# A change to a kernel

A Trainium2 kernel in Tile. Each change is traced through the code before it is run; then its result is given, and at the end why.

## The inputs

From the reference program:

~~~python
D_MODEL = 1024
BATCH = 1
SEQ = 256
DEPTH = 1
GRID_W = 64
CTX_LEN = 256
HGRN_HEADS = 4
HGRN_DK = 128
HGRN_DV = 128
HGRN_W = HGRN_HEADS * HGRN_DK
GLA_HEADS = 4
GLA_DK = 64
GLA_DV = 128
GLA_WK = GLA_HEADS * GLA_DK
GLA_WV = GLA_HEADS * GLA_DV
GLA_GATE_RANK = 16
GLA_GATE_NORMALIZER = 16.0
CHUNK = 64
IN_SIZES = (HGRN_W, HGRN_W, HGRN_W, HGRN_W, HGRN_W,
            GLA_WK, GLA_WK, GLA_WV, GLA_GATE_RANK, GLA_GATE_RANK, GLA_WV,
            D_MODEL, D_MODEL)
IN_DIM = sum(IN_SIZES)
N_EXPERTS = 32
TOP_K = 4
D_EXPERT = 1024
SWIGLU_LIMIT = 7.0
SWIGLU_ALPHA = 1.702
MOE_BLOCK = 256
NORM_EPS = 1e-6
kernel_name = "hybrid_hgrn2_gla_moe_prefix_dit"
_drawn_inputs = setup_inputs
def setup_inputs(seed: int = 0) -> dict:
    key = jax.random.key(seed)
    ks = jax.random.split(key, 27)
    nrm = lambda k, shape, s: jax.random.normal(k, shape, jnp.float32) * s
    gain = lambda k, shape: 1.0 + 0.02 * jax.random.normal(k, shape, jnp.float32)
    D, E, F = D_MODEL, N_EXPERTS, D_EXPERT
    return {
        "x": nrm(ks[0], (BATCH, SEQ, D), 1.0),
        "c": nrm(ks[1], (BATCH, D), 1.0),
        "ctx": nrm(ks[2], (BATCH, CTX_LEN, D), 1.0),
        "c_ctx": nrm(ks[3], (D,), 1.0),
        "w_ada": nrm(ks[4], (DEPTH, D, 6 * D), 0.5 * D ** -0.5),
        "b_ada": nrm(ks[5], (DEPTH, 6 * D), 0.01),
        "g_pre_mix": gain(ks[6], (DEPTH, D)),
        "g_post_mix": gain(ks[7], (DEPTH, D)),
        "g_pre_ffn": gain(ks[8], (DEPTH, D)),
        "g_post_ffn": gain(ks[9], (DEPTH, D)),
        "w_in": nrm(ks[10], (DEPTH, D, IN_DIM), D ** -0.5),
        "hgrn_lb": nrm(ks[11], (DEPTH + 1, 2, HGRN_W), 0.1),
        "hgrn_norm_w": gain(ks[12], (DEPTH, HGRN_DV)),
        "gla_gk_w2": nrm(ks[13], (DEPTH, 2, GLA_GATE_RANK, GLA_WK), GLA_GATE_RANK ** -0.5),
        "gla_gk_b": nrm(ks[14], (DEPTH, 2, GLA_WK), 0.1),
        "gla_norm_w": gain(ks[15], (DEPTH, GLA_DV)),
        "w_up_a": nrm(ks[16], (DEPTH, HGRN_W, D), HGRN_W ** -0.5),
        "w_up_b": nrm(ks[17], (DEPTH, GLA_WV, D), GLA_WV ** -0.5),
        "w_o": nrm(ks[18], (DEPTH, D, D), D ** -0.5),
        "w_router": nrm(ks[19], (DEPTH, D, E), D ** -0.5),
        "b_router": nrm(ks[20], (DEPTH, E), 0.01),
        "w_gate": nrm(ks[21], (DEPTH, E, D, F), D ** -0.5),
        "b_gate": nrm(ks[22], (DEPTH, E, F), 0.01),
        "w_up": nrm(ks[23], (DEPTH, E, D, F), D ** -0.5),
        "b_up": nrm(ks[24], (DEPTH, E, F), 0.01),
        "w_down": nrm(ks[25], (DEPTH, E, F, D), F ** -0.5),
        "b_down": nrm(ks[26], (DEPTH, E, D), 0.01),
    }
def setup_inputs(seed=0):
    import zlib
    import numpy as np
    out = dict(_drawn_inputs(seed))
    spreads = {}
    factors = {'g_post_mix': 4.354,
     'g_post_ffn': 8.0,
     'hgrn_norm_w': 7.767,
     'gla_norm_w': 4.674,
     'b_router': 2.9,
     'b_gate': 8.0,
     'b_up': 8.0,
     'b_down': 8.0}
    for name, (base, spread) in spreads.items():
        noise = np.random.default_rng([zlib.crc32(name.encode()), seed]).standard_normal(out[name].shape)
        drawn = base * np.exp(spread * noise) if base else spread * noise
        out[name] = __import__('jax').numpy.asarray(drawn.astype(out[name].dtype))
    for name, factor in factors.items():
        out[name] = (out[name] * factor).astype(out[name].dtype)
    return out
~~~

## The kernel

This version passes the check below. Parts that the changes do not touch are left out, as marked.

~~~python
from contextlib import ExitStack
import concourse.bass as bass
import concourse.tile as tile
from concourse import mybir
from concourse.masks import make_identity
from concourse._compat import with_exitstack
F32 = mybir.dt.float32
F32R = mybir.dt.float32r
I32 = mybir.dt.int32
BF16 = mybir.dt.bfloat16
U32 = mybir.dt.uint32
AF = mybir.ActivationFunctionType
ALU = mybir.AluOpType
AX = mybir.AxisListType
ENG = mybir.EngineType
PSUM = bass.MemoryType.PSUM
P = 128
D = 1024
KT = D // P
L = 256
T = 512
NB = T // P
EPS = 1e-6
NE = 32
SLOTS = 64
BASE = 32
NG = 2
UNIT = 2048
URGENT = 2000
RING_A = 4
RING_B = 8
RING_C = 4
RING_X = 2
RING_D = 3
REST = 12
ROWS_ACT = 4
BLOCKS = (0, 2, 1, 3)
C_ZB, C_IA, C_OGA, C_QB, C_VB, C_R, C_OGB, C_MGA, C_MGB = (
# ... lines 39 to 48 left out
):
    nc = tc.nc
    dbg = dbg or (lambda name, ap: None)
    def bcast_row(ap, n):
        return bass.AP(tensor=ap.tensor, offset=ap.offset, ap=[[0, P], [1, n]])
    def mm(o, a, b, start, stop):
        nc.tensor.matmul(o, lhsT=a, rhs=b, start=start, stop=stop, skip_group_check=True)
    def mm3(o, a, b, start, stop):
        mm(o, a[0], b[0], start, False)
        mm(o, a[0], b[1], False, False)
        mm(o, a[1], b[0], False, stop)
    def tr(o, i, n=P):
        nc.tensor.transpose(o, i, ident[:n, :n])
    const = ctx.enter_context(tc.tile_pool(name="const", bufs=1, side="left"))
    rings = [ctx.enter_context(tc.tile_pool(name="ring_a", bufs=RING_A, side="left"))]
    slots = [0] * RING_A
    scan_ctx = ExitStack()
    scan = scan_ctx.enter_context(tc.tile_pool(name="scan", bufs=1, side="left"))
    mix_ctx, mid_ctx = ExitStack(), ExitStack()
    mix = mix_ctx.enter_context(tc.tile_pool(name="mix", bufs=1, side="right"))
    mid = mid_ctx.enter_context(tc.tile_pool(name="mid", bufs=1, side="right"))
    ps_ctx = ExitStack()
    pb = ps_ctx.enter_context(tc.tile_pool(name="pb", bufs=3, space=PSUM))
    px = ps_ctx.enter_context(tc.tile_pool(name="px", bufs=2, space=PSUM))
    psc = ps_ctx.enter_context(tc.tile_pool(name="psc", bufs=1, space=PSUM))
    po = ps_ctx.enter_context(tc.tile_pool(name="po", bufs=2, space=PSUM))
# ... lines 75 to 77 left out
    def cols(key, w, c0, n=256):
        stream.append((key, w[:, c0:c0 + n].rearrange("(kt p) n -> p kt n", p=P)))
    def rows_(key, w, k0, n):
        stream.append((key, w[k0 * P:(k0 + n) * P, :].rearrange("(kt p) n -> p kt n", p=P)))
    def load_more():
        while at["load"] < min(at["done"] + len(slots), len(stream)):
            key, src = stream[at["load"]]
            pool = rings[slots[at["turn"] % len(slots)]]
            at["turn"] += 1
            t = pool.tile([P, UNIT], F32, name="wt")
            v = t.rearrange("p (k n) -> p k n", k=src.shape[1])
            nc.sync.dma_start(v, src)
            loaded[key] = v
            at["load"] += 1
    def ring(name, n):
        return ctx.enter_context(tc.tile_pool(name=name, bufs=n, side="left", reuse_waits="tile"))
    def grow(pool, n):
        rings.append(pool)
        slots[:] = [len(rings) - 1] * n + slots[at["turn"] % len(slots):] + slots[:at["turn"] % len(slots)]
        at["turn"] = 0
    def take(key, hold=False):
        assert stream[at["take"]][0] == key, (stream[at["take"]][0], key)
        if not hold:
            at["done"] = at["take"]
        load_more()
        at["take"] += 1
        return loaded.pop(key)
    def both(name, w, c0):
        for h in range(2):
            cols(f"{name}{h}", w, c0 + 256 * h)
    def ada_col(j, h):
        cols(f"ada{j}{h}", w_ada[0], 512 * j + 256 * h)
    later = [(j, h) for j in (6, 7, 8, 9, 4, 5, 10, 11) for h in range(2)]
    spread = {}
    def unit(name, h, w, c0, ada=0):
        cols(f"{name}{h}", w, c0 + 256 * h)
        spread[f"{name}{h}"] = [later.pop(0) for _ in range(min(ada, len(later)))]
        for j, i in spread[f"{name}{h}"]:
            ada_col(j, i)
# ... lines 117 to 130 left out
    def expert_units(nm, e):
        w = {"g": w_gate, "u": w_up, "d": w_down}[nm]
        for k in range(4):
            if nm == "d" and e == NE - 1:
                cols(f"{nm}{e}{k}", w[0, e], 256 * BLOCKS[k])
            else:
                rows_(f"{nm}{e}{k}", w[0, e], 2 * k, 2)
# ... lines 138 to 146 left out
    x_sb = mid.tile([P, 2, D], F32, name="v_a")
    ctx_sb = mid.tile([P, 2, D], F32, name="v_b")
# ... lines 149 to 151 left out
    rows = scan.tile([116, P], F32, name="rows")
# ... lines 153 to 158 left out
    ident = const.tile([P, P], F32, name="ident")
    make_identity(nc, ident)
    ones = scan.tile([P, P], F32, name="ones")
    nc.vector.memset(ones, 1.0)
    half = const.tile([P, 8], F32, name="half")
    nc.vector.memset(half, -0.5)
    mask_f = scan.tile([P, P], F32, name="mask_f")
    mask_b = scan.tile([P, P], F32, name="mask_b")
# ... lines 167 to 170 left out
    iota_s = const.tile([P, SLOTS], F32, name="iota_s")
    nc.gpsimd.iota(iota_s, pattern=[[1, SLOTS]], base=0, channel_multiplier=0,
                   allow_small_or_imprecise_dtypes=True)
    iota_e = iota_s[:, :NE]
    ones_h = const.tile([P, P], BF16, name="ones_h")
    nc.vector.memset(ones_h, 1.0)
    before_h = const.tile([P, P], BF16, name="before_h")
    nc.gpsimd.affine_select(out=before_h, in_=ones_h, pattern=[[1, P]], compare_op=ALU.is_ge, fill=0.0,
                            base=-1, channel_multiplier=-1)
    sel2 = const.tile([P, 2], F32, name="sel2")
# ... lines 181 to 183 left out
    rmask = scan.tile([P, T], F32, name="rmask")
    nc.vector.memset(rmask, 1.0)
    nc.vector.memset(rmask.rearrange("p (b t) -> p b t", t=P)[:, :, 0:1], 0.0)
    pm = [scan.tile([P, 4, P], F32, name=f"pm{d}") for d in range(2)]
    for d in range(2):
        nc.gpsimd.memset(pm[d], 0.0)
    def rsqrt_mean(dst, ss, n):
        nc.vector.tensor_scalar(dst, ss, 1.0 / n, EPS, op0=ALU.mult, op1=ALU.add)
        nc.gpsimd.tensor_tensor(dst, dst, half[:, :dst.shape[1]], op=ALU.pow)
    par_ps = px.tile([P, 4, P], F32, name="px")
    tr(par_ps[:, 0, 0:116], rows, 116)
    par = const.tile([P, 116], F32, name="par")
# ... lines 196 to 199 left out
    cst = scan.tile([P, KT, 32], F32, name="cst")
    nc.gpsimd.memset(cst, 0.0)
    csig = scan.tile([P, 16], F32, name="csig")
    nc.scalar.activation(csig, c_t, AF.Exp, scale=-1.0)
# ... lines 204 to 208 left out
    c_silu = const.tile([P, KT], F32, name="c_silu")
    nc.vector.tensor_copy(c_silu, cst[:, :, 0])
    one = const.tile([P, 1], F32, name="one")
    nc.vector.memset(one, 1.0)
    xn_t = [scan.tile([P, KT // 2, T], F32, name=nm) for nm in ("lf", "cum")]
    for i in range(4):
        src = (x_sb if i < 2 else ctx_sb)[:, i % 2]
        xn = scan.tile([P, D], F32, name=("kt20", "kt21", "qt0", "qt1")[i])
        ss = scan.tile([P, 1], F32, name="ss", bufs=4)
        nc.scalar.activation(scan.tile([P, D], F32, name=f"sp{i % 2}"), src, AF.Square, accum_out=ss)
        rs = scan.tile([P, 1], F32, name="rs", bufs=4)
        rsqrt_mean(rs, ss, D)
        nc.vector.tensor_scalar(xn, src, rs, None, op0=ALU.mult)
        for g in range(2):
            pt = px.tile([P, 4, P], F32, name="px")
# ... lines 224 to 230 left out
    mod = const.tile([P, 48, 2], F32, name="mod")
    def ada_rows(j, h):
        w = take(f"ada{j}{h}")
        ps = px.tile([P, 512], F32, name="px")
        for k in range(KT):
            g = 32 * (k % 4)
            mm(ps[g:g + 32, 0:256], cst[:, k, :], w[:, k, :], k < 4, k >= 4)
        ar = mix.tile([P, 256], F32, name="ar", bufs=2)
        nc.scalar.copy(ar, ps[:, 0:256])
        return ar
    def ada_cols(j, h):
        ar = ada_rows(j, h)
        pc = px.tile([P, 4, P], F32, name="px")
        for cc in range(2):
            mm(pc[:, cc, 0:2], ar[:, cc * P:(cc + 1) * P], sel2, True, True)
        s = slice(4 * j + 2 * h, 4 * j + 2 * h + 2)
        nc.vector.tensor_tensor(mod[:, s, :], pc[:, 0:2, 0:2], bada_t[:, s].unsqueeze(2).to_broadcast([P, 2, 2]),
                                op=ALU.add)
    def gate_gain(i):
        gc = const.tile([P, KT], F32, name="gc", bufs=2)
        nc.vector.tensor_mul(gc, mod[:, 16 + 24 * i:24 + 24 * i, 0], gains[:, i])
        return gc
    def gate_rows(gc, ps, dst, halves=(0, 1)):
        for g in halves:
            pg = ps()
            for k in range(4):
                mm(pg[:, k * P:(k + 1) * P], gc[:, 4 * g + k:4 * g + k + 1].to_broadcast([P, P]), ident, True, True)
            nc.scalar.copy(dst[:, g * 512:(g + 1) * 512], pg)
    unfinished = []
    def finish_ada():
        while unfinished:
            j, h, part = unfinished.pop(0)
            pc = px.tile([P, 4, P], F32, name="px")
            for cc in range(2):
                mm(pc[:, 0, cc:cc + 1], part[:, cc * P:(cc + 1) * P], one, True, True)
            s = slice(4 * j + 2 * h, 4 * j + 2 * h + 2)
            nc.vector.tensor_add(mod[:, s, 0], pc[:, 0, 0:2], bada_t[:, s])
    def between(key):
        finish_ada()
        for j, h in spread[key]:
            w = take(f"ada{j}{h}")
            part = mix.tile([P, 256], F32, name="ar", bufs=2)
            nc.vector.tensor_scalar(part, w[:, 0], c_silu[:, 0:1], None, op0=ALU.mult)
            for k in range(1, KT):
                nc.vector.scalar_tensor_tensor(part, w[:, k], c_silu[:, k:k + 1], part, op0=ALU.mult, op1=ALU.add)
            unfinished.append((j, h, part))
    def split(src):
        kk, n = src.shape[1:]
        pairs = []
        with tc.high_priority(offset=URGENT):
            for k0 in range(0, kk, kk // 2):
                hi, lo = (mix.tile([P, kk // 2, n], F32R, name=nm, bufs=3) for nm in ("whi", "wlo"))
                s = src[:, k0:k0 + kk // 2]
                nc.scalar.copy(hi, s)
                nc.vector.tensor_sub(lo, s, hi.bitcast(F32))
                pairs += [(hi[:, k], lo[:, k]) for k in range(kk // 2)]
        return pairs
    a1 = scan.tile([P, KT, 2], F32, name="a1")
    h_hi = [(mix, mid)[s].tile([P, KT, L], F32R, name=f"h_hi{s}") for s in range(2)]
    h_lo = [(mix, mid)[s].tile([P, KT, L], F32R, name=f"h_lo{s}") for s in range(2)]
    acc_z = [pb.tile([P, 512], F32, name="pb") for _ in range(3)] + [psc.tile([P, 512], F32, name="psc")]
    acc_q = [po.tile([P, 512], F32, name="po") for _ in range(2)]
    def ada_next(i):
        for j in (i // 2, 2 + i // 2):
            ada_cols(j, i % 2)
# ... lines 296 to 321 left out
    lmax = scan.tile([P, 8], F32, name="lmax")
    nc.vector.tensor_max(lmax, lbv[:, 0], lbv[:, 1])
    lexp = scan.tile([P, 2, 8], F32, name="lexp")
    nc.vector.tensor_sub(lexp, lbv, lmax.unsqueeze(1).to_broadcast([P, 2, 8]))
    nc.scalar.activation(lexp, lexp, AF.Exp)
    lsum = scan.tile([P, 8], F32, name="lsum")
    nc.vector.tensor_add(lsum, lexp[:, 0], lexp[:, 1])
    nc.vector.reciprocal(lsum, lsum)
    lb = scan.tile([P, 8], F32, name="lb")
    oml = scan.tile([P, 8], F32, name="oml")
    nc.vector.tensor_mul(lb, lexp[:, 0], lsum)
    nc.vector.tensor_scalar(oml, lb, -1.0, 1.0, op0=ALU.mult, op1=ALU.add)
    def proj_t(key, both_streams, evac):
        w = split(take(key))
        n = 2 if both_streams else 1
        for m in range(2):
            ps = pb.tile([P, 512], F32, name="pb")
# ... lines 339 to 346 left out
    def proj_m(key, ntok, evac):
        w = split(take(key))
        for t in range(ntok):
            ps = pb.tile([P, 512], F32, name="pb")
            o = ps[:, :256]
            s = slice((t % 2) * P, (t % 2 + 1) * P)
            for k in range(KT):
                mm3(o, (h_hi[t // 2][:, k, s], h_lo[t // 2][:, k, s]), w[k], k == 0, k == KT - 1)
            with tc.high_priority(offset=URGENT):
                evac(t, o)
        between(key)
    def decays(d, lf, n, kt, kk, q_t, esc, kscale):
        cum = scan.tile([P, 4, T], F32, name="cum")
# ... lines 360 to 368 left out
        tot = scan.tile([P, 4, NB], F32, name="tot")[:, :n]
        ref = scan.tile([P, 4, NB], F32, name="ref")[:, :n]
        wx = scan.tile([P, 3, n], F32, name="wx")
# ... lines 372 to 394 left out
        qt = scan.tile([P, n, L], F32, name=f"qt{d}" if n == 4 else "qt2")
        nc.scalar.activation(qt, cum[:, :n, 0:L], AF.Exp, scale=-esc)
        nc.scalar.activation(cum[:, :n], cum[:, :n], AF.Exp, scale=esc)
        ws = scan.tile([P, 3, n], F32, name=f"ws{n}{d}")
        nc.scalar.activation(ws, wx, AF.Exp, scale=esc)
# ... lines 400 to 408 left out
        qz = scan.tile([P, 2, 2, L], F32, name=("q_a", "qz1")[d])
# ... lines 410 to 414 left out
    q_a = scan.tile([P, 4, L], F32, name="q_a")
    br_a = []
    for d in range(2):
        sp = scan.tile([P, 4, T], F32, name=f"sp{d}")
        lf = scan.tile([P, 4, T], F32, name="lf")
        def evac_z(g, o):
            nc.scalar.activation(sp[:, g], o, AF.Sigmoid, scale=-1.0)
            nc.scalar.activation(lf[:, g], o, AF.Sigmoid)
# ... lines 423 to 436 left out
    v_a = mid.tile([P, NB, 512], F32, name="v_a")
    for h in range(2):
        proj_m(f"ia{h}", NB, lambda t, o: nc.scalar.copy(v_a[:, t, h * 256:(h + 1) * 256], o))
    def states(br, n, v):
        gw = 4 // n
        m = P // gw
        res = []
        for d in range(2):
            kt, _, ws = br[d]
            first, second = (0, 1) if d == 0 else (1, 0)
            def keys_t(b):
                pt = px.tile([P, 4, P], F32, name="px")
                for g in range(n):
                    tr(pt[:, g], kt[:, g, b * P:(b + 1) * P])
                ks = scan.tile([P, 4, P], F32, name="ks", bufs=2)
                nc.scalar.copy(ks[:, :n], pt[:, :n])
                return ks
            def outer(blocks):
                kss = [keys_t(b) for b in blocks]
                p_ = px.tile([P, 4, P], F32, name="px")
                for g in range(n):
                    for i, b in enumerate(blocks):
                        for hh in range(gw):
                            hs = slice(m * hh, m * hh + m)
                            h = g * gw + hh
                            mm(p_[hs, g, :], kss[i][:, g, hs], v[:, b, h * P:(h + 1) * P],
                               i == 0, i == len(blocks) - 1)
                return p_[:, :n]
            def wb(i):
                return ws[:, i].unsqueeze(2).to_broadcast([P, n, P])
            sc_ = outer((2, 3))
            s1 = scan.tile([P, n, P], F32, name=f"s1{d}")
            s2 = scan.tile([P, n, P], F32, name=f"s2{d}")
# ... lines 470 to 472 left out
            t_ = scan.tile([P, n, P], F32, name="ks", bufs=2)
# ... lines 474 to 477 left out
    def outputs(br, n, v, st, b):
        gw = 4 // n
        o = po.tile([P, 4, P], F32, name="po")
        ts_ = slice(b * P, (b + 1) * P)
        for d in range(2):
            kt, qt, _ = br[d]
            sc_ = psc.tile([P, 4, P], F32, name="psc")
# ... lines 485 to 495 left out
    def gates(nm, nw):
        g_ = mid.tile([P, 2, 512], F32, name="og")
        nwb = scan.tile([P, P], F32, name="nw", bufs=2)
        nc.scalar.dma_start(nwb, bcast_row(nw[0], P))
        for h in range(2):
            def evac(t, o):
                s = g_[:, t, h * 256:(h + 1) * 256]
                nc.scalar.activation(s, o, AF.Sigmoid)
                nc.vector.tensor_mul(s, s, o)
                s = s.rearrange("p (h v) -> p h v", v=P)
                nc.gpsimd.tensor_tensor(s, s, nwb.unsqueeze(1).to_broadcast([P, 2, P]), op=ALU.mult)
            proj_m(f"{nm}{h}", 2, evac)
        return g_
    def readout(hl, o, b, gate):
        sq = scan.tile([P, 4, P], F32, name="ks", bufs=2)
        nc.scalar.activation(sq, o, AF.Square)
        ss = scan.tile([P, 4], F32, name="ss4", bufs=2)
        nc.vector.tensor_reduce(ss, sq, axis=AX.X, op=ALU.add)
        rs = scan.tile([P, 4], F32, name="rs4", bufs=2)
        rsqrt_mean(rs, ss, P)
        y = scan.tile([P, 4, P], F32, name="ks", bufs=2)
        nc.vector.tensor_tensor(y, o, rs.unsqueeze(2).to_broadcast([P, 4, P]), op=ALU.mult)
        nc.vector.tensor_tensor(y, y, gate[:, b].rearrange("p (h v) -> p h v", v=P), op=ALU.mult)
        pt = px.tile([P, 4, P], F32, name="px")
# ... lines 520 to 525 left out
    q_b = scan.tile([P, 2, L], F32, name="q_b")
    k_b = scan.tile([P, 2, T], F32, name="k_b")
    proj_t("qkb0", False, lambda m, o: nc.scalar.activation(q_b[:, m], o, AF.Copy, scale=0.125))
    proj_t("qkb1", True, lambda m, o: nc.scalar.copy(k_b[:, m], o))
    w_r = scan.tile([P, KT * 32], F32, name="w_r").rearrange("p (k n) -> p k n", k=KT)
    nc.scalar.dma_start(w_r, w_in[0, :, C_R:C_R + 32].rearrange("(kt p) n -> p kt n", p=P))
    w2 = scan.tile([P, 512], F32, name="w2").rearrange("p (d n) -> p d n", d=2)
# ... lines 533 to 536 left out
    ps = pb.tile([P, 512], F32, name="pb")
# ... lines 538 to 544 left out
    r_t = scan.tile([P, T], F32, name="r_t")
    nc.scalar.copy(r_t, ps)
    br_b = []
    for d in range(2):
        al = scan.tile([P, 4, T], F32, name="lf")
        ab = scan.tile([P, 4, T], F32, name="cum")
        for g in range(2):
            ps = pb.tile([P, 512], F32, name="pb")
# ... lines 553 to 558 left out
        kt2 = scan.tile([P, 2, T], F32, name=f"kt2{d}")
        br_b.append(decays(d, al, 2, kt2, k_b, q_b, 1.0 / 16.0, None))
    v_b = mid.tile([P, NB, 512], F32, name="v_b")
# ... lines 562 to 564 left out
    y_a = mid.tile([P, 2, 4, L], F32R, name="h_hi1")
# ... lines 566 to 570 left out
    y_b = mid.tile([P, 2, 4, L], F32R, name="h_lo1")
# ... lines 572 to 575 left out
    late = ctx.enter_context(tc.tile_pool(name="late", bufs=1, side="left"))
    ring_x = ring("ring_x", RING_X)
    scratch, x_again = (ring_x.tile([P, UNIT], F32, name="wt") for _ in range(RING_X))
# ... lines 579 to 584 left out
    cb = late.tile([P, NE], F32, name="cb")
    nc.scalar.dma_start(cb, bcast_row(b_router[0], NE))
    brows = []
    for bsrc in (b_gate, b_up):
        brow = mix.tile([P, 2, P], F32, name="ar", bufs=2)
# ... lines 590 to 592 left out
    for nm, brow in zip(("bg", "bu"), brows):
        bt = late.tile([P, 256], F32, name=nm)
        pt = px.tile([P, 4, P], F32, name="px")
# ... lines 596 to 599 left out
    def merge_gate(nm, name):
        dst = mid.tile([P, KT, L], F32, name=name)
        for n in range(2):
            for h in range(2):
                def evac(m, o):
                    nc.scalar.activation(dst[:, 4 * n + 2 * h + m], o, AF.Sigmoid)
                proj_t(f"{nm}{n}{h}", False, evac)
        return dst
    mga = merge_gate("mga", "v_a")
    mgb = merge_gate("mgb", "v_b")
    a2 = late.tile([P, KT], F32, name="a2")
    nc.vector.scalar_tensor_tensor(a2, mod[:, 32:40, 0], 1.0, gffn_t, op0=ALU.add, op1=ALU.mult)
    sh2 = mod[:, 24:32, 0]
    gt1 = scratch[:, :D]
    gate_rows(gate_gain(0), lambda: pb.tile([P, 512], F32, name="pb"), gt1)
    pl = psc.tile([P, 4, P], F32, name="psc")
# ... lines 616 to 618 left out
    nc.vector.tensor_tensor(wr, wr, a2.unsqueeze(2).to_broadcast([P, KT, NE]), op=ALU.mult)
    def logits(pl, src, n):
        pt = px.tile([P, 2, 2, P], F32, name="px")
        for k in range(2):
            for t in range(2):
                tr(pt[:, k, t], src[:, t, (2 * n + k) * P:(2 * n + k + 1) * P])
        tt = mix.tile([P, 2, 2, P], F32, name="tt")
        nc.scalar.copy(tt[:, 0], pt[:, 0])
        nc.vector.tensor_copy(tt[:, 1], pt[:, 1])
        for k in range(2):
            for t in range(2):
                mm(pl[:, t, :NE], tt[:, k, t], wr[:, 2 * n + k], n + k + t == 0, n + k + t == 5)
    pl = psc.tile([P, 4, P], F32, name="psc")
    for n in range(4):
        logits(pl, x1, n)
    sx = late.tile([P, 2], F32, name="sx")
    for t in range(2):
        sq = mix.tile([P, D], F32, name="whi", bufs=3)
        nc.scalar.activation(sq, x1[:, t], AF.Square, accum_out=sx[:, t:t + 1])
    lgx = late.tile([P, 2, NE], F32, name="lgx")
    nc.vector.tensor_copy(lgx, pl[:, 0:2, :NE])
    m_hi = mix.tile([P, KT, L], F32R, name="h_hi0")
    m_lo = mix.tile([P, KT, L], F32R, name="h_lo0")
    for i, (mg, y) in enumerate(((mga, y_a), (mgb, y_b))):
        for n in range(2):
            w = split(take(f"up{'ab'[i]}{n}"))
            for m in range(4):
                ps = pb.tile([P, 512], F32, name="pb")
# ... lines 647 to 659 left out
    mo = xn2 = late.tile([P, 2, D], F32, name="xn2")
    sums = late.tile([P, 3, 2, 4], F32, name="sums")
    pl = psc.tile([P, 4, P], F32, name="psc")
    for n in range(4):
        w = split(take(f"wo{n}"))
        nn = slice(n * 256, (n + 1) * 256)
        for t in range(2):
            ps = pb.tile([P, 512], F32, name="pb")
# ... lines 668 to 671 left out
            with tc.high_priority(offset=URGENT):
                nc.vector.tensor_mul(mo[:, t, nn], o, gt1[:, nn])
                sq = mix.tile([P, 256], F32, name="ar", bufs=2)
                nc.scalar.activation(sq, o, AF.Square, accum_out=sums[:, 0, t, n:n + 1])
                sq = mix.tile([P, 256], F32, name="ar", bufs=2)
                nc.scalar.activation(sq, mo[:, t, nn], AF.Square, accum_out=sums[:, 1, t, n:n + 1])
                sq = mix.tile([P, 256], F32, name="ar", bufs=2)
                nc.vector.scalar_tensor_tensor(sq, mo[:, t, nn], 1.0, x1[:, t, nn], op0=ALU.mult, op1=ALU.mult,
                                               accum_out=sums[:, 2, t, n:n + 1])
            if n and t == 0:
                logits(pl, mo, n - 1)
    logits(pl, mo, 3)
    ssum = late.tile([P, 3, 2], F32, name="ssum")
    nc.vector.tensor_reduce(ssum, sums, axis=AX.X, op=ALU.add)
    rs = const.tile([P, 2], F32, name="rs2", bufs=2)
    rsqrt_mean(rs, ssum[:, 0], D)
    rs2 = const.tile([P, 2], F32, name="rs2", bufs=2)
# ... lines 689 to 696 left out
    lg = late.tile([P, 2, NE], F32, name="lg")
# ... lines 698 to 702 left out
    top = late.tile([P, 2, 8], F32, name="top")
    idx = mix.tile([P, 2, 8], U32, name="idx")
# ... lines 705 to 707 left out
    idf = mix.tile([P, 2, 4], F32, name="idf")
    nc.vector.tensor_copy(idf, idx[:, :, 0:4])
    hit = late.tile([P, 4 * SLOTS], F32, name="s_first").rearrange("p (k e) -> p k e", k=8)
# ... lines 711 to 713 left out
    sel = late.tile([P, 2, NE], BF16, name="sel")
    with nc.allow_low_precision("zeros and ones"):
        nc.vector.tensor_reduce(sel, hit.rearrange("p (t k) e -> p t e k", k=4), axis=AX.X, op=ALU.add)
    pp = psc.tile([P, 4, P], F32, name="psc")
    mm(pp[:, 0, :NE], before_h, sel[:, 0], True, True)
    mm(pp[:, 1, :NE], ones_h, sel[:, 0], True, False)
    mm(pp[:, 1, :NE], before_h, sel[:, 1], False, True)
    mm(pp[:, 2, :NE], ones_h, sel[:, 0], True, False)
    mm(pp[:, 2, :NE], ones_h, sel[:, 1], False, True)
    pos = late.tile([P, 2, NE], F32, name="pos")
    nc.vector.scalar_tensor_tensor(pos, pp[:, 0:2, :NE], 1000.0, sel, op0=ALU.add, op1=ALU.mult)
    nc.vector.tensor_scalar(pos, pos, -1000.0, None, op0=ALU.add)
    s_first = late.tile([P, 4 * SLOTS], F32, name="s_first")[:, :2 * NG * BASE].rearrange("p (t e s) -> p t e s", t=2, e=NG)
    for t in range(2):
        nc.vector.tensor_tensor(s_first[:, t], iota_s[:, :BASE].unsqueeze(1).to_broadcast([P, NG, BASE]),
                                pos[:, t, 0:NG].unsqueeze(2).to_broadcast([P, NG, BASE]), op=ALU.is_equal)
    n_tok = late.tile([1, NE], F32, name="n_tok")
    nc.vector.tensor_copy(n_tok, pp[0:1, 2, :NE])
    dbg("pos", pos)
    ps_ctx.close()
    mix_ctx.close()
    ctx.enter_context(tc.manual_schedule())
    moe = ctx.enter_context(tc.tile_pool(name="moe", bufs=1, side="right"))
    qa = ctx.enter_context(tc.tile_pool(name="qa", bufs=1, space=PSUM))
    q_ = ctx.enter_context(tc.tile_pool(name="q_", bufs=1, space=PSUM))
    qx = ctx.enter_context(tc.tile_pool(name="qx", bufs=1, space=PSUM))
    qt_ = ctx.enter_context(tc.tile_pool(name="qt_", bufs=1, space=PSUM))
# ... lines 741 to 743 left out
    acc = [[qa.tile([P, 512], F32, name=f"acc{t}{q}") for q in range(2)] for t in range(2)]
    def first(e):
        return SLOTS if e == NE - 1 else BASE
    def one_hot(e0, n, ns):
        s = moe.tile([P, 2 * SLOTS], F32, name="oh", bufs=2)[:, :2 * n * ns]
        s = s.rearrange("p (t n s) -> p t n s", t=2, n=n)
        for t in range(2):
            nc.vector.tensor_tensor(s[:, t], iota_s[:, :ns].unsqueeze(1).to_broadcast([P, n, ns]),
                                    pos[:, t, e0:e0 + n].unsqueeze(2).to_broadcast([P, n, ns]), op=ALU.is_equal)
        return s
    def one_hot_more(e, off):
        for t in range(2):
            nc.vector.tensor_scalar(s_more[:, t], iota_s, float(off), pos[:, t, e:e + 1], op0=ALU.add,
                                    op1=ALU.is_equal)
    def bank(turn=True):
        at["bank"] ^= turn
        return q_.tile([P, 512], F32, name=f"q{int(at['bank'])}")
    def gather(xt, s, r, pg):
        n, ns = s.shape[2:]
        pg = pg[:, :4 * n * ns].rearrange("p (k n s) -> p k n s", k=4, n=n)
        for j in range(4):
            k = 4 * r + j
            for t in range(2):
                mm(pg[:, j], xn2[:, t, k * P:(k + 1) * P], s[:, t], t == 0, t == 1)
        for j in range(4):
            k = 4 * r + j
            nc.scalar.activation(xt[:, k], pg[:, j], AF.Identity, scale=a2[:, k:k + 1], bias=sh2[:, k:k + 1])
    have = {}
    def held(key):
        if key not in have:
            have[key] = take(key, hold=True)
        return have[key]
    def values(ap, lo, hi, more_engines=()):
        return {en: nc.values_load(ap, engines=(en,), min_val=lo, max_val=hi,
                                   skip_runtime_bounds_check_because="made of comparisons")
                for en in (ENG.PE, ENG.Activation, ENG.DVE) + more_engines}
    def released():
        at["done"] = at["take"]
        load_more()
    def products(ps, x_, nm, e, ns, wts, between=None):
        n = D * ns // P
        if wts is not held:
# ... lines 786 to 800 left out
        for j in range(4):
# ... lines 802 to 805 left out
            if j == 1 and between:
                between()
    def hidden(i, x_, ns, e, wts, dst, tag="", between=None):
        ps = bank(not tag)
        products(ps, x_, "gu"[i], e, ns, wts, between)
        dst = dst()[:, :D * ns // P]
        nc.scalar.copy(dst, ps[:, :D * ns // P])
        return dst
    def turned(v, i, e):
        c = v.shape[1] // P
        q = KT // c
        pt = qt_.tile([P, 4, P], F32, name="qt_")[:, :c]
        for cc in range(c):
            tr(pt[:, cc], v[:, cc * P:(cc + 1) * P])
        b = bias_t[i].rearrange("p (e q c) -> p e c q", q=q, c=c)[:, e]
        nc.vector.tensor_tensor(v.rearrange("p (c q s) -> p c q s", c=c, q=q),
                                pt.rearrange("p c (q s) -> p c q s", q=q),
                                b.unsqueeze(3).to_broadcast([P, c, q, P // q]), op=ALU.add)
    def short(dt=F32):
        return moe.tile([P, 512], dt, name="short")
    def y_more(dt=F32):
        return moe.tile([P, 512], dt, name="y_more")
    def gate(g, e):
        turned(g, 0, e)
        nc.vector.tensor_scalar(g, g, 7.0, None, op0=ALU.min)
        sg = short()[:, :g.shape[1]]
        nc.scalar.activation(sg, g, AF.Sigmoid, scale=1.702)
        nc.vector.tensor_mul(g, g, sg)
    def up(dst, u, g, e):
        turned(u, 1, e)
        nc.vector.tensor_scalar(u, u, 7.0, -7.0, op0=ALU.min, op1=ALU.max)
        nc.vector.scalar_tensor_tensor(dst, u, 1.0, g, op0=ALU.add, op1=ALU.mult)
    def turn_slots(s, e):
        ns = s.shape[2]
        pt = qx.tile([P, 512], F32, name="qx").rearrange("p (k s) -> p k s", k=4)
        for t in range(2):
            for q in range(P // ns):
                mm(pt[q * ns:(q + 1) * ns, t], s[:, t], ident, True, True)
        for t in range(2):
            for q in range(P // ns):
                mm(pt[q * ns:(q + 1) * ns, 2, 0:1], s[:, t], wgt[:, t, e:e + 1], t == 0, t == 1)
        return pt
    def slots_first(s, e):
        pt = turn_slots(s, e)
        st = moe.tile([P, 2, P], F32R, name="st")
        nc.scalar.copy(st, pt[:, 0:2])
        ws = moe.tile([P, 1], F32, name="ws")
        nc.vector.tensor_copy(ws, pt[:, 2, 0:1])
        return st, ws
    def down(act, e, wts, ws, dst, between=None):
        n = act.shape[1]
        py = bank(bool(between))
        a = act.rearrange("p (c q s) -> p c q s", c=n // P, q=D // n)
        products(py, lambda k: a[:, k % (n // P), k // (n // P)], "d", e, P * n // D, wts, between)
        hi, lo = dst()
        ws = ws()
        nc.scalar.activation(hi, py, AF.Copy, scale=ws[:, 0:1])
        nc.vector.scalar_tensor_tensor(lo, py, ws[:, 0:1], hi.bitcast(F32), op0=ALU.mult, op1=ALU.subtract)
        return [hi, lo]
    def new_y():
        y = moe.tile([P, 2, 512], F32R, name="y")
        return y[:, 0], y[:, 1]
    def scatter(ys, st):
        for t in range(2):
            for y in ys:
                for q in range(2):
                    r = slice(q * SLOTS, (q + 1) * SLOTS)
                    mm(acc[t][q], st[r, t], y[r], False, True)
    g_more = [moe.tile([P, 512], F32, name=f"g_more{i}") for i in range(2)]
    x_more = moe.tile([P, KT * SLOTS], F32, name="x_more")
    s_more = moe.tile([P, 2, SLOTS], F32, name="s_more")
    st_more = moe.tile([P, 2, P], F32R, name="st_more")
    ws_more = moe.tile([P, 1], F32, name="ws_more")
    def blocks(v, ns):
        return v[:, :KT * ns].rearrange("p (c q s) -> p c q s", q=P // ns, s=ns)
    def gather_rows(s, pg):
        ns = s.shape[2]
        n = D * ns // P
        for t in range(2):
            for j in range(P // ns):
                mm(pg[j * ns:(j + 1) * ns, :n], s[:, t], xn2[:, t, j * n:(j + 1) * n], t == 0, t == 1)
        rows = short()[:, :n]
        nc.scalar.copy(rows, pg[:, :n])
        return rows
    def turn_rows(rows, v):
        c, q, ns = v.shape[1:]
        pt = qt_.tile([P, 4, P], F32, name="qt_")[:, :c]
        for cc in range(c):
            tr(pt[:, cc], rows[:, cc * P:(cc + 1) * P])
        a, b = (z.rearrange("p (q c) -> p c q", q=q).unsqueeze(3).to_broadcast([P, c, q, ns]) for z in (a2, sh2))
        nc.vector.tensor_tensor(v, pt.rearrange("p c (q s) -> p c q s", q=q), a, op=ALU.mult)
        nc.vector.tensor_tensor(v, v, b, op=ALU.add)
    def slots_more(s, e, st, ws):
        pt = turn_slots(s, e)
        nc.scalar.copy(st, pt[:, 0:2])
        nc.vector.tensor_copy(ws, pt[:, 2, 0:1])
    def step_more(step, e, s, g, wts, st, ws):
        ns = s.shape[2]
        v = blocks(x_more, ns)
        def x_(k):
            return v[:, k % v.shape[1], k // v.shape[1]]
        if step == 0:
            turn_rows(gather_rows(s, bank(False)), v)
            gate(hidden(0, x_, ns, e, wts, lambda: g, "o"), e)
        elif step == 1:
            slots_more(s, e, st, ws)
            up(g, hidden(1, x_, ns, e, wts, short, "o"), g, e)
        else:
            scatter(down(g, e, wts, lambda: ws, lambda: (short(F32R), y_more(F32R))), st)
    def overflow(x_, *steps):
        e = x_.e
        for arm in tc.Switch(x_.tiles, 3, hint=f"o{e}{steps[0]}"):
            if arm:
                ns = SLOTS // 2 * arm
                for step in steps:
                    step_more(step, e, s_more[:, :, :ns], g_more[e % 2][:, :D * ns // P], held, st_more, ws_more)
    def all_the_rest(g):
        v = values(rest, 0, 1, (ENG.Pool,))
        src = dict(g=w_gate, u=w_up, d=w_down)
        buf = moe.tile([P, 2, 512], F32, name="y").rearrange("p a n -> p (a n)")
        def again(ps, x_, nm, e):
            for k in range(KT):
                nc.gpsimd.dma_start(buf, src[nm][0, e, k * P:(k + 1) * P, :])
                for q in range(2):
                    mm(ps[q * SLOTS:(q + 1) * SLOTS], x_(k), buf[:, q * 512:(q + 1) * 512], k == 0, k == KT - 1)
        st, ws = moe.tile([P, 2, P], F32R, name="st"), moe.tile([P, 1], F32, name="ws")
        for arm in tc.Switch(v, 2):
            if arm == 0:
                continue
            for e in range(NE):
                for off in range(first(e) + SLOTS, L, SLOTS):
                    one_hot_more(e, off)
                    for step in range(3):
                        step_more(step, e, s_more, g, again, st, ws)
    s4, xt4 = s_first, moe.tile([P, KT, NG, BASE], F32, name="xt", bufs=2)
    for r in range(2):
        gather(xt4, s4, r, qx.tile([P, 512], F32, name="qx") if r else bank(False))
    bd = moe.tile([P, 2, 512], F32, name="y")[:NE]
    for h in range(2):
        nc.scalar.dma_start(bd[:, h], b_down[0, :, h * 512:(h + 1) * 512])
    more = late.tile([1, NE], I32, name="more")
    more_f = late.tile([1, 2, NE], F32, name="more_f")
    rest = late.tile([1, 1], I32, name="rest")
    nc.vector.tensor_scalar(n_tok[:, NE - 1:], n_tok[:, NE - 1:], float(first(0) - first(NE - 1)), None, op0=ALU.add)
    for i, n in enumerate((BASE, BASE + SLOTS // 2)):
        nc.vector.tensor_scalar(more_f[:, i], n_tok, float(n), None, op0=ALU.is_gt)
    nc.vector.tensor_add(more, more_f[:, 0], more_f[:, 1])
    nc.vector.tensor_scalar(more_f[:, 0], n_tok, float(BASE + SLOTS), None, op0=ALU.is_gt)
    nc.vector.tensor_reduce(rest, more_f[:, 0], axis=AX.X, op=ALU.max)
    rs2_inv = const.tile([P, 2], F32, name="rs2_inv")
    nc.vector.reciprocal(rs2_inv, rs2)
    gain_ffn = gate_gain(1)
    wgt = late.tile([P, 2, NE], F32, name="wgt")
    wsum = late.tile([P, 2], F32, name="wsum")
# ... lines 960 to 964 left out
    nc.vector.tensor_tensor(wgt, wgt, wsum.unsqueeze(2).to_broadcast([P, 2, NE]), op=ALU.mult)
    dbg("wgt", wgt)
    wt_t = y_more()[:NE, 0:2 * P].rearrange("p (t n) -> p t n", t=2)
    def turn_weights():
        pt = qt_.tile([P, 4, P], F32, name="qt_")
        for t in range(2):
            tr(pt[:NE, t], wgt[:, t])
        nc.vector.tensor_copy(wt_t, pt[:NE, 0:2])
    def start_acc():
        for t in range(2):
            for h in range(2):
                mm(acc[t][h], wt_t[:, t], bd[:, h], True, True)
    def expect(x_, step):
        if x_:
            tc.switch_hint(x_.tiles, 3, label=f"o{x_.e}{step}")
    class Expert:
        pass
    def new(name):
        return lambda: moe.tile([P, D * BASE // P], F32, name=name)
    def spare():
        assert at["load"] == len(stream)
        t = rings[slots[at["turn"] % len(slots)]].tile([P, UNIT], F32, name="wt")
        at["turn"] += 1
        return t
    last = xt_last = None
    for e in range(NE):
        cur = Expert()
        cur.e = e
        i = e % NG
        if i == 0 and e:
            s4, xt4 = ahead
        if e < NE - 1:
            cur.s, xt = s4[:, :, i], xt4[:, :, i]
        else:
            cur.s, xt = s_last[:, :, 0], xt_last
        def x_(k, xt=xt):
            return xt[:, k] if xt is not xt_last else xt[:, k % 4, k // 4]
        cur.tiles = values(more[0:1, e:e + 1], 0, 2)
        def before_gate():
            expect(cur, 0)
            if last:
                up(last.u, last.u, last.g, last.e)
            else:
                turn_weights()
            one_hot_more(e, first(e))
        cur.g = hidden(0, x_, first(e), e, held, new("g") if e < NE - 1 else lambda: g_last, between=before_gate)
        def after_gate():
            expect(last, 2)
            last.st, last.ws = slots_first(last.s, last.e)
            gate(cur.g, cur.e)
        def after_down():
            expect(cur, 1)
            if last:
                scatter(last.y, last.st)
            else:
                gate(cur.g, cur.e)
            if e + NG - i < NE:
                if i == 0:
                    ahead.append(moe.tile([P, KT, NG, BASE], F32, name="xt", bufs=2)[:, :, :ahead[0].shape[2]])
                gather(ahead[1], ahead[0], i, qx.tile([P, 512], F32, name="qx"))
            elif i == 0:
                ahead.append(gather_rows(s_last[:, :, 0], qx.tile([P, 512], F32, name="qx")))
            if not last:
                start_acc()
        if e == NE - 1:
            break
        overflow(cur, 0)
        released()
        if last:
            last.y = down(last.u, last.e, held, lambda: last.ws, new_y, between=after_gate)
            overflow(last, 2)
            released()
        if i == 0 and e + NG < NE:
            ahead = [one_hot(e + NG, min(NG, NE - 1 - e - NG), BASE)]
        if e == NE - 2:
            s_last = one_hot(NE - 1, 1, SLOTS)
            last_t = spare()
            gt2, g_last = last_t[:, :D], last_t[:, D:D + 512]
            xt_last = blocks(last_t[:, D + 512:], SLOTS)
        cur.u = hidden(1, x_, first(e), e, held, new("u"), between=after_down)
        if e == NE - 2:
            turn_rows(ahead[-1], xt_last)
        overflow(cur, 1)
        released()
        if e == REST:
            all_the_rest(g_more[1 - e % 2])
        last = cur
    st = late.tile([P, 4 * SLOTS], F32, name="s_first").rearrange("p (t n) -> p t n", t=2)
    ws = const.tile([P, 1], F32, name="ws")
    def after_last_gate():
        after_gate()
        pt = turn_slots(cur.s, e)
        nc.scalar.copy(st, pt[:, 0:2])
        nc.vector.tensor_copy(ws, pt[:, 2, 0:1])
        gate_rows(gain_ffn, lambda: qx.tile([P, 512], F32, name="qx"), gt2, (0,))
    cur.u = hidden(1, x_, first(e), e, held, lambda: moe.tile([P, 512], F32, name="xt", bufs=2), between=after_last_gate)
    def after_up():
        up(cur.u, cur.u, cur.g, cur.e)
        gate_rows(gain_ffn, lambda: qx.tile([P, 512], F32, name="qx"), gt2, (1,))
    last.y = down(last.u, last.e, held, lambda: last.ws, new_y, between=after_up)
    w = [held(f"d{e}{n}") for n in range(4)]
    overflow(last, 2)
    overflow(cur, 0, 1, 2)
    x1 = xn2
    for t in range(2):
        nc.gpsimd.tensor_scalar(x1[:, t], xn2[:, t], rs2_inv[:, t:t + 1], None, op0=ALU.mult)
    ss = const.tile([P, 2, 4], F32, name="ss4")
    rs = const.tile([P, 2], F32, name="rs2", bufs=2)
    res = spare().rearrange("p (t n) -> p t n", t=2)
    a = cur.u.rearrange("p (c q s) -> p c q s", c=4, q=2)
    def add_last(n, y):
        nn = slice(256 * n, 256 * (n + 1))
        sums = [acc[t][n // 2][:, 256 * (n % 2):256 * (n % 2 + 1)] for t in range(2)]
        for t in range(2):
            mm(sums[t], st[:, t], y, False, True)
        sg = short()
        for t in range(2):
            sq = sg[:, 256 * t:256 * (t + 1)]
            nc.scalar.activation(sq, sums[t], AF.Square, accum_out=ss[:, t, n:n + 1])
            nc.vector.tensor_mul(res[:, 1 - t, nn], sums[1 - t], gt2[:, nn])
    ys = y_more()
    before = None
# ... lines 1087 to 1097 left out
        before = n, y
# ... lines 1099 to 1107 left out
_INS = ["x", "c", "ctx", "c_ctx", "w_ada", "b_ada", "g_pre_mix", "g_post_mix", "g_pre_ffn", "g_post_ffn",
        "w_in", "hgrn_lb", "hgrn_norm_w", "gla_gk_w2", "gla_gk_b", "gla_norm_w", "w_up_a", "w_up_b", "w_o",
        "w_router", "b_router", "w_gate", "b_gate", "w_up", "b_up", "w_down", "b_down"]
def kernel(**inputs):
# ... lines 1112 to 1118 left out
    for name in _INS:
        a = _np.ascontiguousarray(inputs[name])
        arrays[f"in_{name}_dram"] = a
        args.append(nc.dram_tensor(f"in_{name}_dram", a.shape, _mybir.dt.from_np(a.dtype),
                                   kind="ExternalInput").ap())
    args.append(nc.dram_tensor("out_0_dram", (1, 256, 1024), _mybir.dt.float32, kind="ExternalOutput").ap())
# ... lines 1125 to 1129 left out
~~~

## The check

Each version is built for the chip and then run in the instruction-level simulator with its race detector on. The run must end, and the outputs must be finite and agree with the reference within bounds. A version can fail by a data race, a semaphore race, a deadlock, NaN or inf, wrong values, a read of memory that it has not written, or a refusal by the build. The simulator fills memory that was never written with NaN and refuses most reads of bytes that still belong to an earlier tile. Tile gives a tile its slot at its first write; tiles of one tag take their slots in the order in which the code first writes them, while other ready work may be reordered; a deadlock over slots is found when the kernel is built.

## Change 1, to the kernel above

~~~diff
--- before.py
+++ after.py
@@ -24,7 +24,6 @@
 NE = 32
 SLOTS = 64
 BASE = 32
-NG = 2
 UNIT = 2048
 URGENT = 2000
 RING_A = 4
@@ -33,6 +32,7 @@
 RING_X = 2
 RING_D = 3
 REST = 12
+WARM = 15
 ROWS_ACT = 4
 BLOCKS = (0, 2, 1, 3)
 C_ZB, C_IA, C_OGA, C_QB, C_VB, C_R, C_OGB, C_MGA, C_MGB = (
@@ -681,6 +681,12 @@
             if n and t == 0:
                 logits(pl, mo, n - 1)
     logits(pl, mo, 3)
+    warm_to = px.tile([P, 512], F32, name="px")
+    warm_x = mix.tile([P, 1], BF16, name="warm")
+    with nc.allow_low_precision("not used"):
+        nc.gpsimd.tensor_copy(warm_x, sums[:, 0, 1, 3:4])
+    for _ in range(WARM):
+        mm(warm_to, ones_h, warm_x.to_broadcast([P, 512]), True, True)
     ssum = late.tile([P, 3, 2], F32, name="ssum")
     nc.vector.tensor_reduce(ssum, sums, axis=AX.X, op=ALU.add)
     rs = const.tile([P, 2], F32, name="rs2", bufs=2)
@@ -723,10 +729,9 @@
     pos = late.tile([P, 2, NE], F32, name="pos")
     nc.vector.scalar_tensor_tensor(pos, pp[:, 0:2, :NE], 1000.0, sel, op0=ALU.add, op1=ALU.mult)
     nc.vector.tensor_scalar(pos, pos, -1000.0, None, op0=ALU.add)
-    s_first = late.tile([P, 4 * SLOTS], F32, name="s_first")[:, :2 * NG * BASE].rearrange("p (t e s) -> p t e s", t=2, e=NG)
+    s_first = late.tile([P, 4 * SLOTS], F32, name="s_first")[:, :2 * BASE].rearrange("p (t s) -> p t s", t=2)
     for t in range(2):
-        nc.vector.tensor_tensor(s_first[:, t], iota_s[:, :BASE].unsqueeze(1).to_broadcast([P, NG, BASE]),
-                                pos[:, t, 0:NG].unsqueeze(2).to_broadcast([P, NG, BASE]), op=ALU.is_equal)
+        nc.vector.tensor_scalar(s_first[:, t], iota_s[:, :BASE], pos[:, t, 0:1], None, op0=ALU.is_equal)
     n_tok = late.tile([1, NE], F32, name="n_tok")
     nc.vector.tensor_copy(n_tok, pp[0:1, 2, :NE])
     dbg("pos", pos)
@@ -744,12 +749,10 @@
     acc = [[qa.tile([P, 512], F32, name=f"acc{t}{q}") for q in range(2)] for t in range(2)]
     def first(e):
         return SLOTS if e == NE - 1 else BASE
-    def one_hot(e0, n, ns):
-        s = moe.tile([P, 2 * SLOTS], F32, name="oh", bufs=2)[:, :2 * n * ns]
-        s = s.rearrange("p (t n s) -> p t n s", t=2, n=n)
-        for t in range(2):
-            nc.vector.tensor_tensor(s[:, t], iota_s[:, :ns].unsqueeze(1).to_broadcast([P, n, ns]),
-                                    pos[:, t, e0:e0 + n].unsqueeze(2).to_broadcast([P, n, ns]), op=ALU.is_equal)
+    def one_hot(e):
+        s = moe.tile([P, 2 * SLOTS], F32, name="oh", bufs=2)[:, :2 * first(e)].rearrange("p (t s) -> p t s", t=2)
+        for t in range(2):
+            nc.vector.tensor_scalar(s[:, t], iota_s[:, :first(e)], pos[:, t, e:e + 1], None, op0=ALU.is_equal)
         return s
     def one_hot_more(e, off):
         for t in range(2):
@@ -758,17 +761,11 @@
     def bank(turn=True):
         at["bank"] ^= turn
         return q_.tile([P, 512], F32, name=f"q{int(at['bank'])}")
-    def gather(xt, s, r, pg):
-        n, ns = s.shape[2:]
-        pg = pg[:, :4 * n * ns].rearrange("p (k n s) -> p k n s", k=4, n=n)
-        for j in range(4):
-            k = 4 * r + j
-            for t in range(2):
-                mm(pg[:, j], xn2[:, t, k * P:(k + 1) * P], s[:, t], t == 0, t == 1)
-        for j in range(4):
-            k = 4 * r + j
-            nc.scalar.activation(xt[:, k], pg[:, j], AF.Identity, scale=a2[:, k:k + 1], bias=sh2[:, k:k + 1])
     have = {}
+    def warm(n):
+        to = qx.tile([P, 512], F32, name="qx")
+        for _ in range(n):
+            mm(to, ones_h, ones_h.unsqueeze(1).to_broadcast([P, 4, P]), True, True)
     def held(key):
         if key not in have:
             have[key] = take(key, hold=True)
@@ -895,6 +892,7 @@
         a, b = (z.rearrange("p (q c) -> p c q", q=q).unsqueeze(3).to_broadcast([P, c, q, ns]) for z in (a2, sh2))
         nc.vector.tensor_tensor(v, pt.rearrange("p c (q s) -> p c q s", q=q), a, op=ALU.mult)
         nc.vector.tensor_tensor(v, v, b, op=ALU.add)
+        return v
     def slots_more(s, e, st, ws):
         pt = turn_slots(s, e)
         nc.scalar.copy(st, pt[:, 0:2])
@@ -937,9 +935,11 @@
                     one_hot_more(e, off)
                     for step in range(3):
                         step_more(step, e, s_more, g, again, st, ws)
-    s4, xt4 = s_first, moe.tile([P, KT, NG, BASE], F32, name="xt", bufs=2)
-    for r in range(2):
-        gather(xt4, s4, r, qx.tile([P, 512], F32, name="qx") if r else bank(False))
+    def new_xt():
+        return moe.tile([P, KT * BASE], F32, name="xt", bufs=2)
+    ahead = [s_first, gather_rows(s_first, bank(False))]
+    warm(WARM // 3)
+    ahead.append(turn_rows(ahead[1], blocks(new_xt(), BASE)))
     bd = moe.tile([P, 2, 512], F32, name="y")[:NE]
     for h in range(2):
         nc.scalar.dma_start(bd[:, h], b_down[0, :, h * 512:(h + 1) * 512])
@@ -986,19 +986,13 @@
         t = rings[slots[at["turn"] % len(slots)]].tile([P, UNIT], F32, name="wt")
         at["turn"] += 1
         return t
-    last = xt_last = None
+    last = None
     for e in range(NE):
         cur = Expert()
         cur.e = e
-        i = e % NG
-        if i == 0 and e:
-            s4, xt4 = ahead
-        if e < NE - 1:
-            cur.s, xt = s4[:, :, i], xt4[:, :, i]
-        else:
-            cur.s, xt = s_last[:, :, 0], xt_last
+        cur.s, _, xt = ahead
         def x_(k, xt=xt):
-            return xt[:, k] if xt is not xt_last else xt[:, k % 4, k // 4]
+            return xt[:, k % xt.shape[1], k // xt.shape[1]]
         cur.tiles = values(more[0:1, e:e + 1], 0, 2)
         def before_gate():
             expect(cur, 0)
@@ -1018,12 +1012,8 @@
                 scatter(last.y, last.st)
             else:
                 gate(cur.g, cur.e)
-            if e + NG - i < NE:
-                if i == 0:
-                    ahead.append(moe.tile([P, KT, NG, BASE], F32, name="xt", bufs=2)[:, :, :ahead[0].shape[2]])
-                gather(ahead[1], ahead[0], i, qx.tile([P, 512], F32, name="qx"))
-            elif i == 0:
-                ahead.append(gather_rows(s_last[:, :, 0], qx.tile([P, 512], F32, name="qx")))
+            if e < NE - 1:
+                ahead.append(gather_rows(ahead[0], qx.tile([P, 512], F32, name="qx")))
             if not last:
                 start_acc()
         if e == NE - 1:
@@ -1034,16 +1024,13 @@
             last.y = down(last.u, last.e, held, lambda: last.ws, new_y, between=after_gate)
             overflow(last, 2)
             released()
-        if i == 0 and e + NG < NE:
-            ahead = [one_hot(e + NG, min(NG, NE - 1 - e - NG), BASE)]
+        ahead = [one_hot(e + 1)]
+        xt = new_xt()
         if e == NE - 2:
-            s_last = one_hot(NE - 1, 1, SLOTS)
             last_t = spare()
-            gt2, g_last = last_t[:, :D], last_t[:, D:D + 512]
-            xt_last = blocks(last_t[:, D + 512:], SLOTS)
+            gt2, g_last, xt = last_t[:, :D], last_t[:, D:D + 512], last_t[:, D + 512:]
         cur.u = hidden(1, x_, first(e), e, held, new("u"), between=after_down)
-        if e == NE - 2:
-            turn_rows(ahead[-1], xt_last)
+        ahead.append(turn_rows(ahead[1], blocks(xt, first(e + 1))))
         overflow(cur, 1)
         released()
         if e == REST:
@@ -1057,7 +1044,9 @@
         nc.scalar.copy(st, pt[:, 0:2])
         nc.vector.tensor_copy(ws, pt[:, 2, 0:1])
         gate_rows(gain_ffn, lambda: qx.tile([P, 512], F32, name="qx"), gt2, (0,))
-    cur.u = hidden(1, x_, first(e), e, held, lambda: moe.tile([P, 512], F32, name="xt", bufs=2), between=after_last_gate)
+    res = spare().rearrange("p (t n) -> p t n", t=2)
+    u_last = spare()
+    cur.u = hidden(1, x_, first(e), e, held, lambda: u_last, between=after_last_gate)
     def after_up():
         up(cur.u, cur.u, cur.g, cur.e)
         gate_rows(gain_ffn, lambda: qx.tile([P, 512], F32, name="qx"), gt2, (1,))
@@ -1070,7 +1059,6 @@
         nc.gpsimd.tensor_scalar(x1[:, t], xn2[:, t], rs2_inv[:, t:t + 1], None, op0=ALU.mult)
     ss = const.tile([P, 2, 4], F32, name="ss4")
     rs = const.tile([P, 2], F32, name="rs2", bufs=2)
-    res = spare().rearrange("p (t n) -> p t n", t=2)
     a = cur.u.rearrange("p (c q s) -> p c q s", c=4, q=2)
     def add_last(n, y):
         nn = slice(256 * n, 256 * (n + 1))
~~~

### Trace

1. Hunks in order.
   - `NG` goes and `WARM = 15` comes.
   - After `logits(pl, mo, 3)`: a `px` tile `warm_to`, a `mix` tile `warm_x` [128,1] BF16, a Pool copy and 15 matmuls.
   - `s_first` becomes [P,2,32], built by `tensor_scalar`.
   - `one_hot(e)` makes one expert's [P,2,first(e)] in tag `oh` (2 buffers).
   - `gather` goes; `warm(n)` writes a `qx` tile.
   - `turn_rows` returns `v`.
   - `new_xt()` is [P,256] in tag `xt` (2 buffers). The prologue uses `gather_rows`, `warm(5)` and `turn_rows`.
   - The loop unpacks `cur.s, _, xt = ahead`; `x_` indexes by `xt.shape[1]`.
   - `after_down` gathers rows every trip to e=30 through `qx` and `short`.
   - After `down`: `one_hot(e + 1)`, `new_xt()`, and at e=30 the tail of `last_t`. `turn_rows` runs after every `u` of the loop.
   - `res` and `u_last` are two `spare()` tiles taken before the last `u`.

2. Warm matmuls in the first part. Who writes `sums[:, 0, 1, 3:4]`? `accum_out=sums[:, 0, t, n:n + 1]` with t=1, n=3, which comes earlier. The Pool copy goes SBUF to SBUF, so the ban on GpSimd in PSUM is not touched. The value is a finite sum of squares, and BF16 holds its range. The stationary operand is `ones_h` and the moving one is 512 columns of step 0. The output is 512 fp32, exactly one bank. All 15 carry `True, True` and are full-height writes by one engine; the Trainium skill's PSUM page says matmul writes land in issue order. Nobody reads `warm_to`, and `px` has two slots. The slot it takes held earlier `logits` tiles, whose copies to `tt` do not depend on the warm matmuls, so no cycle forms.

3. `warm(5)`: `to` is [128,512] and the moving operand is [128,4,128] with step 0 in the middle, so 512 elements against 512. The ranks differ, 2-D out and 3-D in. Does the builder compare ranks or counts? No printed line pairs these ranks, and the Trainium skill does not say; the counts do match and `ones_h` is written by the memset. This stays a small open risk. `qx` has one slot; its next writer is again PE, and no reader remains.

4. `s_first`: the slice [:, :64] of 256 columns, as (t s) with t=2, s=32. `tensor_scalar` takes in `iota_s[:, :32]` [P,32] and the scalar `pos[:, t, 0:1]` [P,1], both fp32 in SBUF. `pos` is written just above. Bytes read later are columns 0..63, all written. Later st = late `s_first` comes after slots_first of expert 0, in trip 1.

5. Gathering for 32 slots: `ns = s.shape[2]` = 32, n = 256. Outputs go to partitions j*32, j=0..3, columns 0..255. With t outermost, t=0 starts each quadrant and t=1 adds. The zero region is bank × quadrant per the PSUM page, so the start for j=1 leaves the bits of j=0 alone. Every partition 0..127 is written before `nc.scalar.copy(rows, pg[:, :n])`.

6. Layout: row partition 32j+s, column cc*128+p holds feature 256j+128cc+p, so k = 2j+cc. `blocks(new_xt(), 32)` gives q=4, c=2. `turn_rows` puts pt[:, cc] split (q s) into v[:, cc, q, s]. `x_` reads xt[:, k%2, k//2] = [cc, j]. This agrees. `a2` as "(q c) -> c q" uses index 2q+c = k, also correct. For e=31: ns=64, n=512, q=2, c=4, tail of `last_t` 2048-1536 = 512 = KT*64 columns, read k%4, k//4, where k = 4j+cc. Correct. All 256 or 512 columns are written by the first tensor_tensor, so nothing reads NaN. Multiply and add are rounded separately now, which is a change of fp32 ulps only, well after routing is decided.

7. Lifetime of `short` (one slot) under the manual order. Prologue: rows written, `turn_rows` reads them, then later tiles. Trip 0: `after_down` runs `gate(cur.g, cur.e)` first, whose `sg` is read by the tensor_mul, then rows take the slot. Between those rows and `turn_rows(ahead[1], ...)` stand only `start_acc`, the rest of the `u` products and the copy to `u`; none asks for `short`. Middle trip e=12: `scatter`, rows, `u`, `turn_rows`, then `overflow(cur, 1)`, then `all_the_rest`, which may take `short` freely. Trip 30 has the same order. No tile is requested over a later reader.

8. Lifetime of `oh`: `one_hot(1)` is written in trip 0, read by gather in trip 0 and by `slots_first(last.s...)` in trip 2's down. `one_hot(3)` is written in trip 2 after that down. `one_hot(2)`, from trip 1, has the other slot. Two slots suffice. At the end, experts 30 and 31 hold both, and nothing new is requested.

9. Lifetime of `xt`: the prologue writes slot 0 and trip 0 reads it for g and u. Its turn_rows writes slot 1. Trip 1's turn_rows writes slot 0 after all of trip 0's reads. In trip 30 the tile from `new_xt()` is replaced by the `last_t` tail and never written; as slots come at the first write it takes none. The closure `x_(k, xt=xt)` bound the old tile as a default, so the reassignment before `hidden(1, ...)` does not redirect `u`.

10. `ahead` at `after_down`: it was reset to `[one_hot(e + 1)]` before `hidden(1)`, the callback appends index 1, and after that index 2. Unpacking three works in each trip, 31 included. `g_last` and `gt2` come from `last_t` before trip 31 uses them.

11. Could `spare()` ask for a ring tile still needed? The printed ring constants sum to 4+8+4+2+3 = 21, although the grow calls are left out. Takes end g31, u31, d30, d31, 16 units in all. Before them come u30 (4) and d29. If all 21 are in rotation, `last_t` takes over the last d29 unit, `res` u30 unit 0 and `u_last` u30 unit 1. The reads of u30 end with `overflow(cur, 1)` of trip 30, before the new tiles' first writes. In count, 16+3 = 19 fits 21. The original already took `last_t` and `res`; the one addition is `u_last`. The assertion on `at["load"]` already held at trip 30. `dst()[:, :512]` cuts `u_last` to 512, so `cur.u.rearrange` with c=4, q=2 has the same shape.

12. PSUM sharing in the loop: `gather_rows` uses `qx` after `slots_first` of the same trip has copied out; its ACT copy precedes the next PE write through the tile wait. The `turn_rows` bank `qt_` is taken after `turned` of expert e has been read. In the prologue `bank(False)` is the same call that stood there before. The two-engine bank collision warning is answered by these waits, since writer and reader share a tile or its slot each time.

13. Names: `i`, `s4`, `xt4`, `s_last`, `xt_last` and `gather` have no printed use left. Space: `xt` shrinks by 2 KiB and `mix` gains one tiny tile; the total of the mix phase cannot be formed.

14. Weighing: the riskiest new access is the rows in `short`, held across the rest of `u`; it closes on `ahead.append(turn_rows(ahead[1], ...))` standing before `overflow(cur, 1)`. What remains open is the rank mismatch in `warm`, the tiny `warm` tile in a tight phase and the unseen ring growth, each a build matter. The forecast is a pass.

Verdict before the run: it passes the check (chance of passing: 81 in 100).

### Result

The version passed the check.

## Why change 1 passed

A near version produced NaN or inf:

~~~text
NonfiniteError: ar_3950 has 123 nan elements, 0.18768310546875%
~~~

From that version to this one:

~~~diff
--- before.py
+++ after.py
@@ -683,6 +683,9 @@
     logits(pl, mo, 3)
     warm_to = px.tile([P, 512], F32, name="px")
+    warm_x = mix.tile([P, 1], BF16, name="warm")
+    with nc.allow_low_precision("not used"):
+        nc.gpsimd.tensor_copy(warm_x, sums[:, 0, 1, 3:4])
     for _ in range(WARM):
-        mm(warm_to, ones_h, sq.bitcast(BF16), True, True)
+        mm(warm_to, ones_h, warm_x.to_broadcast([P, 512]), True, True)
     ssum = late.tile([P, 3, 2], F32, name="ssum")
     nc.vector.tensor_reduce(ssum, sums, axis=AX.X, op=ALU.add)
~~~

The place most easily broken is the moving operand of the 15 warm matmuls. `warm_to` is never read, but the simulator stops on NaN in what an instruction reads, so even unused arithmetic must take finite numbers. The message decides this rule.

The near version passed `sq.bitcast(BF16)`. At that point `sq` is the last `name="ar"` tile, [128,256] F32, filled by the `scalar_tensor_tensor` on `mo` and `x1`. The bitcast makes 512 BF16 columns, half of them the low 16 bits of fp32 values. Those bits are mantissa, close to random, and about 1 in 256 has an all-ones exponent field, nearly always NaN. That predicts about 127 NaN among 128 × 512 = 65536 elements. The message gives 123, and 123 / 65536 = 0.1877 %, its percentage. The message names `ar_3950` but no instruction, so this tile is likely.

Here `nc.gpsimd.tensor_copy(warm_x, sums[:, 0, 1, 3:4])` converts by value. The source is the accumulated sum of squares of `o`, written by `accum_out=sums[:, 0, t, n:n + 1]` at t=1, n=3, and it is finite. `warm_x.to_broadcast([P, 512])` repeats it over 512 columns, one PSUM bank of fp32. Before the expert loop, `warm` uses `ones_h` for both operands, also finite.

On a chip. No chip run of this version is shown, and a pass in the simulator leaves that open.

The trace in hindsight. The forecast was right. Step 2 decided it: it named the writer of `sums[:, 0, 1, 3:4]`, called the value finite and checked that BF16 holds its range, which is what the near version lacked. It did not ask what reinterpreted bits would do.



The pass settles step 3's doubt: the builder and simulator accept a [128,512] output with a [128,4,128] moving operand. It also settles that the extra `warm` tile fits and that `u_last` causes no failure. Step 11 rested on `grow` calls that are left out; given 21 slots in rotation, its counts hold: 16 units still needed plus 3 spare tiles make 19.

To carry over. When a dummy matmul is added only to keep the tensor engine busy, check that its operands are finite in the dtype they are read as. A `bitcast` of finite fp32 data to BF16 can hold NaN patterns, while a converting copy of an in-range value does not.
